# A change to a kernel

A Trainium2 kernel in Tile. Each change is traced through the code before it is run; then its result is given, and at the end why.

## The inputs

From the reference program:

~~~python
D_MODEL = 1024
BATCH = 1
SEQ = 1024
DEPTH = 2
S5_WIDTH = D_MODEL // 2
S5_GROUP = 16
S5_GROUPS = S5_WIDTH // S5_GROUP
S5_STATE = 64
DT_MIN = 0.001
DT_MAX = 0.1
HEAD_DIM = 64
N_Q_HEADS = 8
N_KV_HEADS = 2
Q_PER_KV = N_Q_HEADS // N_KV_HEADS
ATT_WIDTH = N_Q_HEADS * HEAD_DIM
KV_WIDTH = N_KV_HEADS * HEAD_DIM
WINDOW = 128
BLOCK = 128
NUM_BUCKETS = 32
MAX_DISTANCE = 128
D_FF = ((8 * D_MODEL // 3 + 255) // 256) * 256
RMS_EPS = 1e-6
NEG_INF = -1e30
IN_WIDTH = S5_WIDTH + ATT_WIDTH + 2 * KV_WIDTH + 2 * D_MODEL
kernel_name = "hybrid_s5_swa_gated_encoder"
_drawn_inputs = setup_inputs
def setup_inputs(seed: int = 0) -> dict:
    key = jax.random.key(seed)
    ks = jax.random.split(key, 24)
    f32 = jnp.float32
    nrm = lambda k, shape, s: jax.random.normal(k, shape, f32) * s
    G, P, H = S5_GROUPS, S5_STATE, S5_GROUP
    lam_im = jnp.broadcast_to(math.pi * jnp.arange(P, dtype=f32), (DEPTH, 2, G, P))
    return {
        "x": jax.random.normal(ks[0], (BATCH, SEQ, D_MODEL), f32),
        "norm1_g": 1.0 + nrm(ks[1], (DEPTH, D_MODEL), 0.02),
        "norm2_g": 1.0 + nrm(ks[2], (DEPTH, D_MODEL), 0.02),
        "final_g": 1.0 + nrm(ks[3], (D_MODEL,), 0.02),
        "w_in": nrm(ks[4], (DEPTH, D_MODEL, IN_WIDTH), D_MODEL ** -0.5),
        "s5_lambda_re": -0.5 + nrm(ks[5], (DEPTH, 2, G, P), 0.01),
        "s5_lambda_im": lam_im + nrm(ks[6], (DEPTH, 2, G, P), 0.01),
        "s5_log_dt": jax.random.uniform(ks[7], (DEPTH, 2, G), f32, math.log(DT_MIN), math.log(DT_MAX)),
        "s5_b_re": nrm(ks[8], (DEPTH, 2, G, P, H), (2 * H) ** -0.5),
        "s5_b_im": nrm(ks[9], (DEPTH, 2, G, P, H), (2 * H) ** -0.5),
        "s5_c_re": nrm(ks[10], (DEPTH, 2, G, H, P), P ** -0.5),
        "s5_c_im": nrm(ks[11], (DEPTH, 2, G, H, P), P ** -0.5),
        "s5_d": nrm(ks[12], (DEPTH, S5_WIDTH), 1.0),
        "s5_w_glu": nrm(ks[13], (DEPTH, S5_WIDTH, S5_WIDTH), S5_WIDTH ** -0.5),
        "attn_sink": nrm(ks[14], (DEPTH, N_Q_HEADS), 0.1),
        "rel_bias": nrm(ks[15], (NUM_BUCKETS, N_Q_HEADS), 0.1),
        "w_branch_a": nrm(ks[16], (DEPTH, S5_WIDTH, D_MODEL), S5_WIDTH ** -0.5),
        "w_branch_b": nrm(ks[17], (DEPTH, ATT_WIDTH, D_MODEL), ATT_WIDTH ** -0.5),
        "w_out": nrm(ks[18], (DEPTH, D_MODEL, D_MODEL), D_MODEL ** -0.5),
        "ffn_w_gate": nrm(ks[19], (DEPTH, D_MODEL, D_FF), D_MODEL ** -0.5),
        "ffn_w_up": nrm(ks[20], (DEPTH, D_MODEL, D_FF), D_MODEL ** -0.5),
        "ffn_w_down": nrm(ks[21], (DEPTH, D_FF, D_MODEL), D_FF ** -0.5),
    }
def setup_inputs(seed=0):
    import zlib
    import numpy as np
    out = dict(_drawn_inputs(seed))
    spreads = {}
    factors = {'norm1_g': 7.339,
     'norm2_g': 2.683,
     'final_g': 3.003,
     's5_lambda_re': 8.0,
     'attn_sink': 8.0,
     'rel_bias': 7.718}
    for name, (base, spread) in spreads.items():
        noise = np.random.default_rng([zlib.crc32(name.encode()), seed]).standard_normal(out[name].shape)
        drawn = base * np.exp(spread * noise) if base else spread * noise
        out[name] = __import__('jax').numpy.asarray(drawn.astype(out[name].dtype))
    for name, factor in factors.items():
        out[name] = (out[name] * factor).astype(out[name].dtype)
    return out
~~~

## The kernel

This version passes the check below. Parts that the changes do not touch are left out, as marked.

~~~python
import math
import numpy as np
import concourse.bass as bass
import concourse.tile as tile
from concourse import mybir
F32 = mybir.dt.float32
F32R = mybir.dt.float32r
I32 = mybir.dt.int32
AF = mybir.ActivationFunctionType
ALU = mybir.AluOpType
ADD, SUB, MUL = ALU.add, ALU.subtract, ALU.mult
PSUM = bass.MemoryType.PSUM
# ... lines 13 to 15 left out
DM = 1024
KT = DM // P
HC = 512
DEPTH = 2
NPAIR = 16
NFF = 22
# ... lines 22 to 27 left out
M_U, M_Q, M_K, M_V, M_GA, M_GB = 0, 4, 8, 9, 10, 18
# ... lines 29 to 40 left out
W_BUFS = 3
# ... lines 42 to 45 left out
    def __init__(self, src, n, slots=False):
        self.src, self.n, self.slots = src, n, slots
# ... lines 48 to 51 left out
        self.src = quad.src[0]
        self.hi = self.lo = None
class Quad:
    def __init__(self, src1, src2):
        self.src = (src1, src2)
        self.raw = [None, None]
        self.a, self.b, self.c, self.d, self.e = (QuadPart(self, k) for k in "abcde")
# ... lines 59 to 68 left out
class Trunk:
# ... lines 70 to 74 left out
    def A(self, name, dt=F32):
        return self.pa.tile([P, HC], dt, tag="a", name=name)
    def PS(self, name):
        return self.pp.tile([P, HC], F32, tag="p", name=name)
    def split(self, src, name):
        hi, lo = self.A(name + "h", F32R), self.A(name + "l", F32R)
        self.nc.scalar.copy(hi, src)
        self.nc.vector.tensor_tensor(lo, src, hi.bitcast(F32), SUB)
        return hi, lo
# ... lines 84 to 95 left out
    def quad_part(self, g):
        nc, V, q = self.nc, self.nc.vector, g.quad
        r1, r2 = q.raw
        lo, up = slice(0, HC), slice(HC, DM)
        if g.kind == "a":
            src = r1
        elif g.kind == "b":
            src = self.pw.tile([P, DM], F32, tag="sm", name="sm", bufs=1)
# ... lines 104 to 107 left out
        elif g.kind == "c":
            src = self.A("s3")
            V.tensor_tensor(src, r1[:, lo], r2[:, lo], SUB)
        else:
            src = r2[:, up] if g.kind == "d" else q.s4
# ... lines 113 to 118 left out
    def parts(self, g):
# ... lines 120 to 124 left out
        else:
            g.hi = self.pw.tile([P, DM], F32R, tag="whi", name="whi", bufs=W_BUFS)
            g.lo = self.pw.tile([P, DM], F32R, tag="wlo", name="wlo", bufs=W_BUFS)
        nc.scalar.copy(g.hi[:, :n], g.raw[:, :n])
        nc.vector.tensor_tensor(g.lo[:, :n], g.raw[:, :n], g.hi[:, :n].bitcast(F32), SUB)
    def chain(self, ps, g, off, xs, part=None):
# ... lines 131 to 140 left out
    def piece(self, ps, g, off, xs, start):
        from functools import partial
        mm = partial(self.nc.tensor.matmul, skip_group_check=not start)
        for k, (xh, xl) in enumerate(xs):
            s = off + k * P
            wh, wl = g.hi[:, s:s + P], g.lo[:, s:s + P]
            mm(ps, lhsT=wh, rhs=xh, start=start and k == 0, stop=False)
            mm(ps, lhsT=wh, rhs=xl, start=False, stop=False)
            mm(ps, lhsT=wl, rhs=xh, start=False, stop=k == len(xs) - 1)
# ... lines 150 to 153 left out
        for i, (_, gs) in enumerate(self.seq):
# ... lines 155 to 161 left out
        for i, (fn, gs) in enumerate(self.seq):
# ... lines 163 to 227 left out
    def bias_tile(self, head):
        b = self.A(f"bias{head}")
        src = bass.AP(tensor=self.brow.tensor, offset=self.brow.offset + head * HC, ap=[[1, P], [1, 384]])
        self.nc.sync.dma_start(b[:, 0:384], src)
        return b
    def square_acc(self, x, acc, first, eng=None):
# ... lines 234 to 251 left out
        V = Later(nc.vector)
# ... lines 253 to 255 left out
        for _ in range(3):
# ... lines 257 to 272 left out
    def normed(self, x, h, gi, name, out, keep=None):
        nc = self.nc
        ys = {}
        for m in range(KT + 1):
            if m < KT:
                ys[m] = self.A("y")
                nc.vector.scalar_tensor_tensor(ys[m], x(m), self.gains[:, gi, m:m + 1], self.r[h], MUL, MUL)
            if m:
                y = ys.pop(m - 1)
                out[m - 1] = self.split(y, name)
                if keep is not None:
# ... lines 284 to 286 left out
    def first_half(self, h):
        nc = self.nc
        xs = []
        for m in range(KT):
            x = self.A("x")
            nc.sync.dma_start(x, self.t["xt"][m, h])
            xs.append(x)
        return xs
    def first_pair(self, h, m, x):
        nc, g = self.nc, self.gains[:, 0, m:m + 1]
        hi, lo = self.A("xgh", F32R), self.A("xgl", F32R)
        nc.scalar.activation(hi, x, AF.Copy, scale=g)
        nc.vector.scalar_tensor_tensor(lo, x, g, hi.bitcast(F32), MUL, SUB)
        self.xg[h][m] = (hi, lo)
    def s5_scalars(self):
        nc = self.nc
        V = self.later = Later(nc.vector)
# ... lines 304 to 310 left out
        def tmp():
            return pool.pop()
        def exp(out, x):
# ... lines 314 to 317 left out
            V.tensor_scalar(k, k, MAGIC, None, SUB)
# ... lines 319 to 338 left out
        V.tensor_scalar(k, k, MAGIC, None, SUB)
# ... lines 340 to 353 left out
        V.tensor_scalar(r, r, MAGIC, None, SUB)
        V.tensor_tensor(k, k, r, SUB)
# ... lines 356 to 369 left out
        V.tensor_scalar(nr, ar, 1.0, None, SUB)
# ... lines 371 to 380 left out
        V.tensor_tensor(a, a, b, SUB)
        V.tensor_tensor(ci, a, den, MUL)
        self.keep = keep
        self.sp = [[[self.pd.tile([P, HC], F32, name=f"sp{l}_{q}_{k}") for k in range(3)] for q in range(NPAIR)]
                   for l in range(DEPTH)]
        self.ed = [[self.pd.tile([P, 240], F32, name=f"ed{l}_{q}") for q in range(4)] for l in range(DEPTH)]
    def cmul(self, outr, outi, xr, xi, yr, yi, t):
        V = self.nc.vector
        V.tensor_tensor(outr, xr, yr, MUL)
        V.tensor_tensor(t, xi, yi, MUL)
        V.tensor_tensor(outr, outr, t, SUB)
# ... lines 392 to 395 left out
    def steps(gen, n):
        return [(lambda: next(gen, None),) for _ in range(n)]
    def s5_layer_scalars(self, l):
        nc, V = self.nc, self.nc.vector
# ... lines 400 to 427 left out
        PB, PX, PC = self.A("PB"), self.A("PX"), self.A("PC")
        for ri, s in ((0, pr), (1, pi)):
            sv = s[:, 0:9 * D].rearrange("p (k d q) -> p d q k", d=2, q=NPAIR)
            vb, vx = (t.rearrange("p (d q j r) -> p d q j r", d=2, q=NPAIR, r=2) for t in (PB, PX))
            vc = PC.rearrange("p (r d q j) -> p r d q j", r=2, d=2, q=NPAIR)[:, ri]
            for d, b, c in ((0, sv[:, 0, :, 7::-1], sv[:, 0, :, 1:9]), (1, sv[:, 1, :, 0:8], sv[:, 1, :, 8:0:-1])):
                nc.scalar.copy(vb[:, d, :, :, ri], b)
                nc.scalar.activation(vx[:, d, :, :, 1 - ri], b, AF.Copy, scale=-1.0 if ri else 1.0)
                nc.scalar.copy(vc[:, d], c)
# ... lines 437 to 445 left out
        for tc_, ts_, kc, ks, lv in ((v(E2c), v(E2s), 5, 8, 4), (e1[:, 0], e1[:, 1], 6, 9, 2)):
            pc_, ps_ = K[:, kc, sl], K[:, ks, sl]
# ... lines 448 to 460 left out
        for c in range(2):
            nc.scalar.copy(ea[:, 0, :, c], e1[:, c])
            nc.scalar.activation(ea[:, 1, :, 1 - c], e1[:, c], AF.Copy, scale=-1.0 if c else 1.0)
        self.prep = dict(Br=Br, Bi=Bi, Cr=Cr, Ci=Ci, PB=PB, PX=PX, PC=PC, E2c=E2c, E2s=E2s, EA=EA)
    def s5_prep_items(self, l):
# ... lines 466 to 469 left out
        for q, g in enumerate(gens):
            run = self.steps(g, 4)
            out += run[0:2]
            cost += [2.1, 2.1]
            if len(pe) == PE_BEHIND:
                out.append(pe.pop(0))
                cost.append(0.3)
            out.append(run[2])
            cost.append(2.1 if l or q < TB_EARLY else 0)
            pe.append(run[3])
        return out + pe, cost + [0.3] * len(pe)
    def s5_table(self, l, q):
        nc, p = self.nc, self.prep
        S4 = [P, 2, 8, 16]
        TB, tmp = self.A("TB"), self.A("tt")
# ... lines 485 to 489 left out
        V = nc.vector
# ... lines 491 to 494 left out
        nc.scalar.copy(t[:, :, :, 64:], half)
# ... lines 496 to 498 left out
    def s5_table_early(self, l, q):
        self.nc.gpsimd.dma_start(self.sp[l][q][2], self.s5_table(l, q))
    def s5_prep_pair(self, l, q):
        nc, V, p = self.nc, self.nc.vector, self.prep
# ... lines 503 to 505 left out
        sp = self.sp[l][q]
# ... lines 507 to 520 left out
        if q % 4 == 0:
# ... lines 522 to 524 left out
            for r, src in ((0, p["Br"]), (1, p["Bi"])):
                sv = src.rearrange("p (d q h) -> p q d h", d=2, q=NPAIR)[:, q:q + 4]
                for g in range(2):
                    nc.scalar.copy(bd[64 * g:64 * g + 64, r, g], sv[64 * g:64 * g + 64])
# ... lines 529 to 539 left out
        V.tensor_tensor(o[:, :, 1], o[:, :, 1], t1, SUB)
        for g in range(2):
            dst = bass.AP(tensor=sp[1].tensor, offset=sp[1].offset + g * 256, ap=[[HC, 64], [64 * HC, 2], [1, 256]])
# ... lines 543 to 547 left out
        ps = self.PS("pswb")
# ... lines 549 to 552 left out
        nc.scalar.copy(WBT, ps)
        nc.gpsimd.dma_start(sp[0], WBT)
# ... lines 555 to 558 left out
        self.taps.append((BD.rearrange("p (q d r m) -> p q d r m", q=4, d=2, r=2)[:, i],
                          CA.rearrange("p (r d c) -> p d r c", d=2, r=2), cc))
        if i == 3:
            self.psE = self.PS("psE")
            for d, dst, win in ((1, slice(0, 112), slice(16, 128)), (0, slice(128, 240), slice(0, 112))):
                for r in range(2):
                    for k, (bd, ca, _) in enumerate(self.taps):
                        nc.tensor.matmul(self.psE[32 * k:32 * k + 32, dst], lhsT=bd[:, d, r], rhs=ca[:, d, r, win],
                                         start=r == 0, stop=r == 1)
            for n, (d, r) in enumerate(((0, 0), (0, 1), (1, 0), (1, 1))):
                for k, (bd, _, cc) in enumerate(self.taps):
                    nc.tensor.matmul(self.psE[32 * k:32 * k + 32, 112:128], lhsT=bd[:, d, r], rhs=cc[r][:, d],
                                     start=n == 0, stop=n == 3)
        if i == 3:
            es = self.A("es")
            nc.scalar.copy(es[:, 0:240], self.psE[:, 0:240])
            qq = l * 4 + q // 4
            V.scalar_tensor_tensor(es[:, 112:128], self.m16, self.s5d[:, qq:qq + 1], es[:, 112:128], MUL, ADD)
            nc.gpsimd.dma_start(self.ed[l][q // 4], es[:, 0:240])
# ... lines 578 to 585 stand in the diff
        def half(h):
            def run(part=None):
                if part != 1:
                    st[h] = self.PS(f"pj{m}")
                self.chain(st[h], g, 0, (xs or self.hn)[h], part)
                if apart is None and part != 0:
                    done(h, st[h])
            return run
        if apart is not None:
            apart.extend([(lambda: done(0, st[0]),), (lambda: done(1, st[1]),)])
# ... lines 596 to 599 left out
    def natural(self, ps, h, dst, scale=1.0, rev=False, r=None):
        pv = ps.rearrange("p (j n) -> p j n", j=4)
        for T in range(2):
            o = dst[T][:, ::-1] if rev else dst[T]
            o = o.rearrange("p (n j) -> p j n", j=8)[:, 4 * h:4 * h + 4]
            w = slice(64 * T, 64 * T + 64)
            if r is None:
# ... lines 607 to 610 left out
    def tile_kv(self, l, m, store, xs=None):
        def done(h, ps):
            if h == 0:
                store.extend([self.A("kv0"), self.A("kv1")])
            self.natural(ps, h, store, r=xs and self.r)
        return self.proj(l, m, done, xs)
    def key_tiles(self, kn, kv, T):
        kk = self.kt[kv, T] = self.A(f"kk{kv}{T}")
        for o in (slice(0, 64), slice(64, 128)):
            self.nc.scalar.copy(kk[o], kn[T][64 * kv:64 * kv + 64])
    def value_tiles(self, vn):
        nc = self.nc
        for T in range(2):
            pt = self.PS("vt")
            for b in range(4):
                nc.tensor.transpose(pt[:, b * P:(b + 1) * P], vn[T][:, b * P:(b + 1) * P], self.ident)
            self.vt.append(self.A("vt"))
            nc.scalar.copy(self.vt[T], pt)
    def tile_q(self, l, i, xs=None):
        st = {}
        def done(h, ps):
            if h == 0:
                st["qn"] = [self.A("qn0"), self.A("qn1")]
            qn = st["qn"]
            self.natural(ps, h, qn, 0.125, rev=True, r=xs and self.r)
            if h == 0:
                return
            for T in range(2):
                self.qt[i, T] = qn[T]
        return self.proj(l, M_Q + i, done, xs)
    def tile_u(self, l, i):
        nc = self.nc
        def done(h, ps):
            u = self.A("u")
            nc.scalar.copy(u, ps)
            nc.gpsimd.dma_start(self.ud[i][:, 4 * h:4 * h + 4, :], u.rearrange("p (j n) -> p j n", j=4))
        return self.proj(l, M_U + i, done)
    def tile_gate(self, l, m0, i, store):
        nc = self.nc
        def done(h, ps):
            th = self.A(f"th{h}")
            nc.scalar.activation(th, ps, AF.Tanh, scale=0.5)
            store[i, h] = self.pd.tile([P, HC], F32, name=f"g{l}_{m0}_{i}_{h}")
            nc.gpsimd.dma_start(store[i, h], th)
        return self.proj(l, m0 + i, done)
    def att_scores(self, l, kv, b):
        nc, V = self.nc, self.nc.vector
        k0, k1 = max(b - 1, 0), min(b + 2, 8)
        n = (k1 - k0) * P
# ... lines 660 to 664 left out
        spans = [(a, min(k1, (a // 4 + 1) * 4)) for a in range(k0, k1) if a == k0 or a % 4 == 0]
        for i in range(2):
            pss = [self.PS("s") for _ in range(2)]
            q = self.qt[2 * kv + i, Tq]
            for a, e in spans:
                for j, ps in enumerate(pss):
                    r = slice(64 * j, 64 * j + 64)
                    nc.tensor.matmul(ps[:, (a - k0) * P:(e - k0) * P], lhsT=q[r, (3 - oq) * P:(4 - oq) * P],
                                     rhs=self.kt[kv, a // 4][r, (a % 4) * P:(a % 4 + e - a) * P], start=a == k0, stop=e == k1)
            for j, ps in enumerate(pss):
                h = 2 * i + j
                hd = 4 * kv + h
# ... lines 677 to 679 left out
                ex.append(x)
# ... lines 681 to 683 left out
        V.tensor_tensor(es, nm, self.sink[:, l, 4 * kv:4 * kv + 4], ADD)
        nc.scalar.activation(es, es, AF.Exp)
        return ex, k0, k1, sm
    def att_scale(self, l, kv, ex, k0, k1, sm):
        nc, V = self.nc, self.nc.vector
        n = (k1 - k0) * P
# ... lines 690 to 694 left out
    def att_transpose(self, ex, k0, k1):
        nc = self.nc
        out = []
        for k in range(k1 - k0):
            ps = self.PS("pt")
            for h in range(4):
                nc.tensor.transpose(ps[:, h * P:(h + 1) * P], ex[h][:, k * P:(k + 1) * P], self.ident)
            out.append(self.A("p"))
            nc.scalar.copy(out[k], ps)
        return out
    def att_values(self, kv, b, pt, k0, k1):
        nc = self.nc
        ps = self.PS("pv")
        n = k1 - k0
        for k in range(n):
            vb = k0 + k
            v = self.vt[vb // 4][:, vb % 4 * P + 64 * kv:vb % 4 * P + 64 * kv + 64]
# ... lines 712 to 715 left out
        T, o = divmod(b, 4)
        if o == 0:
            for i in range(2):
                self.yb[2 * kv + i, T] = self.A(f"yb{kv}{i}")
        for i in range(2):
            nc.vector.tensor_copy(self.yb[2 * kv + i, T][:, (3 - o) * P:(4 - o) * P], ps[:, i * P:(i + 1) * P])
    def att_pairs(self, kv):
        nc = self.nc
        for i in range(2):
            kt = 2 * kv + i
            for h in range(2):
                hi, lo = self.A(f"ybh{kt}", F32R), self.A(f"ybl{kt}", F32R)
                for T in range(2):
                    s = self.yb[kt, T][:, ::-1].rearrange("p (n j) -> p j n", j=8)[:, 4 * h:4 * h + 4]
                    w = slice(64 * T, 64 * T + 64)
                    ho = hi.rearrange("p (j n) -> p j n", j=4)[:, :, w]
                    lw = lo.rearrange("p (j n) -> p j n", j=4)[:, :, w]
                    nc.scalar.copy(ho, s)
                    nc.vector.tensor_tensor(lw, s, ho.bitcast(F32), SUB)
                self.ybp[h][kt] = (hi, lo)
    def bias_load(self, kv):
        for h in range(4 * kv, 4 * kv + 4):
# ... lines 738 to 744 stand in the diff
            self.att_scale(l, u // 8, *stage[u])
        def transpose(u):
            ex, k0, k1, _ = stage[u]
            stage[u] = (self.att_transpose(ex, k0, k1), k0, k1)
        def values(u):
            self.att_values(u // 8, u % 8, *stage.pop(u))
        taken = 0
        for i in range(18):
            want = min(len(fill), round(per * (i + 1)) + max(0, i - 15))
            self.add(fill[taken:want])
            taken = max(taken, want)
            if i < 16:
                self.item(lambda u=i: scores(u))
            if l == 0 and 0 <= i - 1 < TB_MID - TB_EARLY:
                self.item(lambda q=TB_EARLY + i - 1: self.s5_table_early(0, q))
            if 0 <= i - 2 < 16:
                self.item(lambda u=i - 2: values(u))
            if 0 <= i - 1 < 16:
                self.item(lambda u=i - 1: transpose(u))
            if i < 16:
                self.item(lambda u=i: scale(u))
# ... lines 766 to 772 stand in the diff
        nc = self.nc
        st = {}
        for k, nm in enumerate(("wbt", "ca", "tb")):
            if l == 0 and k == 2 and q >= TB_MID:
                st[nm] = self.s5_table(l, q)
                continue
            st[nm] = self.A("s5" + nm)
            nc.sync.dma_start(st[nm], self.sp[l][q][k])
        uk = self.A("s5uk")
        m, o = divmod(q, 4)
        ut = self.ud[m]
        src = bass.AP(tensor=ut.tensor, offset=ut.offset + 32 * o * 1024, ap=[[128, P], [16 * 1024, 2], [1, P]])
        nc.sync.dma_start(uk[:, 0:256].rearrange("p (g n) -> p g n", g=2), src)
        ed = self.ed[l][m]
        for g in range(2):
            src = bass.AP(tensor=ed.tensor, offset=ed.offset + (32 * o + 16 * g) * 240 + 112,
                          ap=[[240, 16], [-16, 8], [1, 128]])
            nc.sync.dma_start(uk[:, 256 + g * P:256 + (g + 1) * P], src)
        st["uk"] = uk
        return st
    def s5_states(self, l, q, st):
        nc, V = self.nc, self.nc.vector
        ps = self.PS("s5x")
# ... lines 796 to 814 left out
        V.tensor_tensor(av[:, :, 1], av[:, :, 1], bv[:, :, 1], SUB)
# ... lines 816 to 826 left out
        V.tensor_tensor(Sv[:, :, 0], Sv[:, :, 0], bv[:, :, 0], SUB)
        V.tensor_tensor(Sv[:, :, 1], Sv[:, :, 1], bv[:, :, 1], ADD)
        SG = self.A("s5sg")
        for g in range(2):
            for r in range(2):
                nc.scalar.copy(SG[64 * r:64 * r + 64, g * 256:(g + 1) * 256].rearrange("p (d n) -> p d n", d=2),
                               Sv[64 * g:64 * g + 64, :, r])
        st["S"] = SG
    def s5_output(self, l, i, st):
        nc = self.nc
        ys = self.PS("s5y")
        for k in range(2):
# ... lines 839 to 841 left out
            for g in range(2):
                y = ys[:, (2 * g + k) * P:(2 * g + k + 1) * P]
# ... lines 844 to 848 left out
        nc.scalar.activation(t, ys, AF.Square, scale=math.sqrt(0.044715))
        for k in range(2):
            st.pop(2 * i + k)
        st["y", i] = ys, t
    def s5_gelu(self, i, st):
        nc, V = self.nc, self.nc.vector
        ys, t = st["y", i]
        w = self.A("s5w")
        V.scalar_tensor_tensor(w, t, 1.0, ys, ADD, MUL)
        nc.scalar.activation(t, w, AF.Tanh, scale=math.sqrt(2.0 / math.pi))
    def s5_store(self, i, st):
        nc = self.nc
        ys, t = st.pop(("y", i))
        m, o = divmod(2 * i, 4)
        zt = self.zd[m]
        nc.vector.scalar_tensor_tensor(t, t, 1.0, ys, ADD, MUL)
# ... lines 865 to 876 left out
    def s5_items(self, l, fill, per):
        st = self.s5_st
        fill = list(fill)
        taken = [0]
        N = NPAIR // 2
        def filler(x):
            want = max(taken[0], min(len(fill), round(per * x)))
            self.add(fill[taken[0]:want])
            taken[0] = want
        def load(q):
            st[q] = self.s5_load(l, q)
        for i in range(N + 4 - S5_LEAD):
            j, o = i + S5_LEAD - 1, i + S5_LEAD - 3
            on, out, end, more = S5_LEAD <= j < N, 0 <= o < N, 0 <= o - 1 < N, j + 1 < N
            if end:
                self.item(lambda i=o - 1: self.s5_store(i, st))
            if out:
                self.item(lambda i=o: self.s5_output(l, i, st))
            if on:
                self.item(lambda q=2 * j: self.s5_states(l, q, st[q]))
            if more:
                self.item(lambda q=2 * j + 2: load(q))
            filler(i + 0.5)
            if on:
                self.item(lambda q=2 * j + 1: self.s5_states(l, q, st[q]))
            if out:
                self.item(lambda i=o: self.s5_gelu(i, st))
            if more:
                self.item(lambda q=2 * j + 3: load(q))
            filler(i + 1)
        return fill[taken[0]:]
    def pair_weights(self, name, l, i):
        return Granule(self.t[name][l, i].rearrange("p m k c -> p (m k c)"), DM)
    def branch_items(self, l, name, xs, ths, done):
# ... lines 911 to 913 left out
        def fetch(k):
            if k < 16 and k not in ld:
                ld[k] = [self.A("thr") for _ in ths]
                for t, th in zip(ld[k], ths):
                    self.nc.sync.dma_start(t, th[order[k]])
        gs = [self.pair_weights(name, l, i) for i in range(4)]
        for k, (m, h) in enumerate(order):
            def run(k=k, m=m, h=h, g=gs[m // 2]):
                for j in range(k, k + 3):
                    fetch(j)
                ps = self.PS("br")
                self.chain(ps, g, (m % 2) * HC, xs(h))
                done(m, h, ps, *ld.pop(k))
            out.append((run, gs[m // 2]))
        return out
    def glu_items(self, l):
        nc, V = self.nc, self.nc.vector
# ... lines 931 to 938 left out
        def pairs(k):
            for h in range(2):
                zp[h][k] = self.split(z[k, h], f"zp{k}")
        def run(h, m):
            ps = self.PS("glu")
            self.chain(ps, gs[m // 2], (m % 2) * HC, zp[h])
            t = self.A("gt")
            nc.scalar.activation(t, ps, AF.Tanh, scale=0.25)
            V.scalar_tensor_tensor(t, t, 1.0, z[m, h], ADD, MUL)
            hi, lo = self.A(f"yah{m}", F32R), self.A(f"yal{m}", F32R)
            nc.scalar.activation(hi, t, AF.Copy, scale=0.25)
            V.scalar_tensor_tensor(lo, t, 0.25, hi.bitcast(F32), MUL, SUB)
            self.ya[h][m] = (hi, lo)
        for h in range(2):
            for m in range(4):
                out.append((lambda h=h, m=m: run(h, m), gs[m // 2]))
# ... lines 955 to 960 stand in the diff
        self.acc = [None, None]
        self.hn2 = [[None] * KT, [None] * KT]
        src = self.t["xt"] if l == 0 else self.hs
        pst = {}
        def run(m, h, g, part=None):
            if part != 1:
                x = self.h2[m, h] = self.A("h2")
                nc.sync.dma_start(x, src[m, h])
                pst[m, h] = self.PS("wo")
            ps, x = pst[m, h], self.h2[m, h]
            self.chain(ps, g, 0, self.mg[h], part)
            if part == 0:
                return
            V.tensor_tensor(x, x, ps, ADD)
            nc.gpsimd.dma_start(self.hs[m, h], x)
            if m == 0:
                self.acc[h] = self.A(f"sqb{h}")
            self.square_acc(x, self.acc[h], m == 0)
# ... lines 979 to 981 left out
        items = [((lambda part=None, m=m, h=h: run(m, h, gs[m], part)), gs[m]) for m, h in order]
        return items
    def norm_parts(self, h, name, gi=None, x=None, dst=None, keep=None):
        st = {}
        def apply():
            if "gen" not in st:
                dst()[h] = [None] * KT
                st["gen"] = self.normed(x, h, gi, name, dst()[h], keep)
            next(st["gen"], None)
        return [(lambda: st.__setitem__(0, self.rstd_a(self.acc[h])),),
                (lambda: self.r.__setitem__(h, self.rstd_b(st[0], f"{name}{h}")),)] + [(apply,)] * 4
    @staticmethod
    def halves(run):
        return [(lambda: run[0](0),) + run[1:], (lambda: run[0](1),) + run[1:]]
    def ffn_items(self, l, fill, head):
        nc, V = self.nc, self.nc.vector
# ... lines 998 to 1001 left out
        early = quads < 4
        ys = {} if early else None
        hx = {}
        def gate(f, h, g, st, part=None):
            if part != 1:
                st[h, "g"] = self.PS("fg")
            self.chain(st[h, "g"], g, 0, self.hn2[h], part)
# ... lines 1009 to 1011 left out
        def up(f, h, g, st, part=None):
            if part != 1:
                st[h, "u"] = self.PS("fu")
            self.chain(st[h, "u"], g, 0, self.hn2[h], part)
        def up_out(f, h, st):
# ... lines 1017 to 1019 left out
            ff[h][f] = self.split(s, f"ff{f % 6}")
        def down(gi, m, h, g):
            f0, n = groups[gi]
            if gi < last:
                ps = self.PS("dn")
                self.chain(ps, g, 0, [ff[h][f] for f in range(f0, f0 + n)])
                t = self.A("dx")
                nc.scalar.copy(t, ps)
# ... lines 1028 to 1030 left out
            for at in orders[gi][k:k + 3]:
                if at not in hx:
                    hx[at] = self.A("h2")
                    nc.sync.dma_start(hx[at], self.hs[at])
            self.h2[m, h] = hx.pop((m, h))
            ps = self.PS("dn")
            self.chain(ps, g, 0, [ff[h][f] for f in range(f0, f0 + n)])
            x = self.h2[m, h]
            V.tensor_tensor(x, x, ps, ADD)
            if m == 0:
                self.acc[h] = self.A(f"sqc{h}")
            self.square_acc(x, self.acc[h], m == 0)
            if l == 0:
                nc.gpsimd.dma_start(self.hs[m, h], x)
        n0, n1 = (self.norm_parts(h, "rf", 2 * l + 1, lambda m, h=h: self.h2[m, h], lambda: self.hn2, ys) for h in range(2))
        main = []
# ... lines 1047 to 1082 stand in the diff
            def second():
                b["u2"] = self.A("qu")
                V.tensor_tensor(b["u2"], b["p1"], b["y"], ADD)
            def gate0():
                b["s0"] = self.A("ts")
                nc.scalar.activation(b["s0"], b["x"], AF.Tanh, scale=0.5)
            def third():
                V.tensor_tensor(b["p1"], b["p1"], b["y"], ADD)
                b["c22"] = self.A("qc")
                V.tensor_tensor(b["c22"], b["p1"], b["v"], ADD)
            def half0():
                s = b["s0"]
                V.scalar_tensor_tensor(s, s, 1.0, b["x"], ADD, MUL)
                V.tensor_tensor(b["p1"], b["p1"], b["w"], ADD)
                V.scalar_tensor_tensor(s, b["p1"], 0.5, s, MUL, MUL)
                ff[0][f] = self.split(s, "ffa")
            def gate1():
                V.tensor_tensor(b["u2"], b["u2"], b["v"], ADD)
                b["s1"] = self.A("ts")
                nc.scalar.activation(b["s1"], b["u2"], AF.Tanh, scale=0.5)
            def half1():
                s = b["s1"]
                V.scalar_tensor_tensor(s, s, 1.0, b["u2"], ADD, MUL)
                V.scalar_tensor_tensor(s, b["c22"], 0.5, s, MUL, MUL)
                ff[1][f] = self.split(s, "ffb")
            return p, [(fn,) for fn in (first, second, gate0, third, half0, gate1, half1)]
        for f in range(min(NFF, quads)):
            gg = Granule(self.t["w_gate"][l, f].rearrange("p k c -> p (k c)"), DM)
            gu = Granule(self.t["w_up"][l, f].rearrange("p k c -> p (k c)"), DM)
# ... lines 1112 to 1116 left out
            blocks.append((G, go, U, uo))
        made = {f: quad_items(f) for f in range(quads, NFF)}
        orders = {}
        for gi, (f0, n) in enumerate(groups):
            for f in range(f0, f0 + n):
                if f in made:
                    p, e = made[f]
# ... lines 1124 to 1126 left out
                    if f + 1 < f0 + n:
                        main += [made[f + 1][0][0]]
# ... lines 1129 to 1131 left out
                if f == 0:
                    G1, go1, U1, uo1 = blocks[1]
                    a, b, c = (self.halves(x) for x in head[-3:])
                    g, u = self.halves(G[0]), self.halves(U[0])
                    main += head[:-3] + [a[0], n0[0], a[1], b[0], n0[1], n0[2], b[1], n0[3], c[0], n0[4], n0[5], c[1],
                                         g[0], n1[0], g[1], go[0], u[0], n1[1], n1[2], u[1], n1[3], n1[4], G1[0], n1[5],
# ... lines 1138 to 1142 left out
            if gi == last:
                def start_next():
                    self.acc = [None, None]
                main.append((start_next,))
# ... lines 1147 to 1151 left out
            if f0 + n == quads:
                if early:
                    extra = [(lambda j=j: sums(j),) for j in range(4)] + \
                            [(lambda j=j, k=k: sum_pairs(j, k),) for k in (1, 0, 2, 3) for j in range(4)]
                else:
                    extra = [it for j in range(4) for it in
                             [(lambda j=j: sums(j),)] + [(lambda j=j, k=k: sum_pairs(j, k),) for k in (1, 0, 2, 3)]]
                w = 4 if early else 12
# ... lines 1160 to 1163 left out
        if fill:
            a = len(head) + 12
            b = fill_end
            main = main[:a] + self.mix(main[a:b], *fill) + main[b:]
        return main
    def build(self):
        nc, V = self.nc, self.nc.vector
        self.hs = self.pd.tile([KT, 2, P, HC], F32, name="hs")
        self.hn = [[None] * KT, [None] * KT]
        self.acc, self.r = [None, None], [None, None]
        xs = {}
        self.xg = [[None] * KT, [None] * KT]
        self.gains = self.pc.tile([P, 5, KT], F32, name="gains")
        def square(h, m):
            if m == 0:
                self.acc[h] = self.A(f"sqa{h}")
            self.square_acc(xs[h][m], self.acc[h], m == 0)
        def start():
# ... lines 1182 to 1184 left out
            xs[0] = self.first_half(0)
            self.fetch_to(2)
            xs[1] = self.first_half(1)
# ... lines 1188 to 1190 left out
            for h in range(2):
                self.ahead(h + 1)
                for m in range(KT):
                    self.first_pair(h, m, xs[h][m])
        self.item(start)
        tail = []
        for l in range(DEPTH):
# ... lines 1198 to 1205 left out
            kn, vn = [], []
            first = None if l else self.xg
            kc, ke = self.two(self.tile_kv, l, M_K, kn, first)
            vc, ve = self.two(self.tile_kv, l, M_V, vn, first)
            qc, qe = self.two(self.tile_q, l, 0, first)
            q1 = self.tile_q(l, 1, first)
            keys = [(lambda kn=kn, kv=kv, T=T: self.key_tiles(kn, kv, T),) for kv in range(2) for T in range(2)]
            vals = (lambda vn=vn: self.value_tiles(vn),)
            bias0 = (lambda: self.bias_load(0),)
            pairs = [(lambda: self.att_pairs(0),), (lambda: self.att_pairs(1),)]
            us = [it for i in range(4) for it in self.tile_u(l, i)]
            q23 = self.tile_q(l, 2) + self.tile_q(l, 3)
# ... lines 1218 to 1224 stand in the diff
            for k, (ld, sts) in enumerate(zip(loads, states)):
                a = 18 - 2 * S5_LEAD + k
                tail_items.setdefault(a - 2, []).append(ld)
                tail_items.setdefault(a, []).append(sts)
            if l == 0:
                nsink = (lambda: V.tensor_scalar(self.nsink, self.sink, -1.0, None, MUL),)
                scal = [(lambda: self.later.issue(10),)] * 3 + [(lambda: self.later.issue(len(self.later.calls)),)]
                def squares(h):
                    for m in range(KT):
# ... lines 1234 to 1236 left out
                self.add([(start_layer,), kc[0], vc[0], sq[0], kc[1], n0[0], sq[1], vc[1], n0[1], ke[0], ve[0], n1[0], n0[2],
                          qc[0], n1[1], n0[3], ke[1], ve[1], qe[0], n0[4], qc[1], n0[5], n1[2], qe[1], q1[0], n1[3], scal[0],
                          n1[4], scal[1], q1[1], n1[5], scal[2], nsink])
                self.strict = range(len(self.seq))
                prep, cost = self.s5_prep_items(0)
                mixed = self.mix(us + gb, scal[3:] + prep, [1] + cost)
                b0, b1 = self.steps(self.bias_rows(), 2)
                mixed = mixed[:14] + [b0] + mixed[14:20] + [b1] + mixed[20:]
                self.add(mixed[:-12] + keys[:2] + mixed[-12:-6] + [vals] + mixed[-6:-2] + [bias0] + mixed[-2:])
# ... lines 1246 to 1257 stand in the diff
            def done_a(m, h, ps, t, b):
                V.scalar_tensor_tensor(b, b, 1.0, self.mb.pop((m, h)), ADD, MUL)
                V.scalar_tensor_tensor(t, t, 1.0, ps, ADD, MUL)
                V.tensor_tensor(t, t, b, ADD)
                hi, lo = self.A(f"mgh{m}", F32R), self.A(f"mgl{m}", F32R)
                nc.scalar.activation(hi, t, AF.Copy, scale=0.5)
                V.scalar_tensor_tensor(lo, t, 0.5, hi.bitcast(F32), MUL, SUB)
                self.mg[h][m] = (hi, lo)
            bb = self.branch_items(l, "w_br_b", lambda h: self.ybp[h], (), done_b)
            ba = self.branch_items(l, "w_br_a", lambda h: self.ya[h], (ta, tb), done_a)
            early, split, glu = self.glu_items(l)
# ... lines 1269 to 1275 stand in the diff
            left = left[n:]
            if l == 0:
                rest = left + ba
            else:
                rest = left + [it for p in zip(bb, ba) for it in p]
            self.add(rest)
            ffn = self.ffn_items(l, self.s5_prep_items(1) if l == 0 else None, self.w_out_items(l))
            if l == 0:
                tail = ffn[-16:]
                self.add(ffn[:-16])
            else:
                self.add(ffn[:-8])
                ends = [self.norm_parts(0, "rz"), self.norm_parts(1, "rz")]
                self.add(ffn[-8:-6] + [ends[0][0]] + ffn[-6:-5] + [ends[0][1]] + ffn[-5:-4] + [(lambda: self.finish(0),)] +
                         ffn[-4:] + list(ends[1][:2]) + [(lambda: self.finish(1),)])
    def two(self, make, *args):
        self.apart = []
        c = make(*args)
        e = self.apart
        self.apart = None
        return c, e
    @staticmethod
    def mix(a, b, costs=None):
        costs = costs or [1] * len(b)
        total, out, t, done = sum(costs), [], 0, 0
        for i, it in enumerate(a):
            out.append(it)
            while t < len(b) and done + costs[t] / 2 <= total * (i + 1) / len(a):
                done += costs[t]
                out.append(b[t])
# ... lines 1306 to 1309 left out
        nc, V = self.nc, self.nc.vector
# ... lines 1311 to 1314 left out
def trunk(tc, t):
    from contextlib import ExitStack
    with ExitStack() as s:
        pc = s.enter_context(tc.tile_pool(name="pc", bufs=1))
        pm = s.enter_context(tc.tile_pool(name="pm", bufs=1))
        pw = s.enter_context(tc.tile_pool(name="pw", bufs=1))
        pa = s.enter_context(tc.tile_pool(name="pa", bufs=N_SLOTS))
        pp = s.enter_context(tc.tile_pool(name="pp", bufs=8, space=PSUM))
        pd = s.enter_context(tc.tile_pool(name="pd", bufs=1, space=DRAM))
# ... lines 1324 to 1331 left out
def _constants():
# ... lines 1333 to 1335 left out
    onehot = np.zeros((32, HC), np.float32)
    mask = np.full((8, HC), NEG, np.float32)
    for i in range(HC):
# ... lines 1339 to 1343 left out
def _layout(a):
# ... lines 1345 to 1355 left out
    x = f["x"].reshape(P, 8, DM).transpose(2, 1, 0).reshape(KT, P, 2, HC).transpose(0, 2, 1, 3)
# ... lines 1357 to 1360 left out
    s5b = np.stack([pair(f[k]).reshape(DEPTH, P, HC) for k in ("s5_b_re", "s5_b_im")], axis=1)
    s5c = np.stack([pair(f[k].transpose(0, 1, 2, 4, 3)).reshape(DEPTH, P, HC) for k in ("s5_c_re", "s5_c_im")], axis=1)
    out = {
        "xt": x,
        "gains": gains.reshape(5, KT, P).transpose(2, 0, 1),
        "w_in": cols(f["w_in"], KT, 26),
# ... lines 1367 to 1370 left out
        "w_gate": cols(f["ffn_w_gate"], KT, NFF),
        "w_up": cols(f["ffn_w_up"], KT, NFF),
        "w_down": cols(f["ffn_w_down"], NFF, KT),
        "s5p": s5p, "s5b": s5b, "s5c": s5c,
        "s5d": f["s5_d"].reshape(DEPTH * 4, P).T,
# ... lines 1376 to 1380 left out
def kernel(**inputs):
# ... lines 1382 to 1388 left out
    t["out"] = nc.dram_tensor("out", (KT, 2, P, HC), F32, kind="ExternalOutput").ap()
# ... lines 1390 to 1395 left out
~~~

## The check

Each version is built for the chip and then run in the instruction-level simulator with its race detector on. The run must end, and the outputs must be finite and agree with the reference within bounds. A version can fail by a data race, a semaphore race, a deadlock, NaN or inf, wrong values, a read of memory that it has not written, or a refusal by the build. The simulator fills memory that was never written with NaN and refuses most reads of bytes that still belong to an earlier tile. Tile gives a tile its slot at its first write; tiles of one tag take their slots in the order in which the code first writes them, while other ready work may be reordered; a deadlock over slots is found when the kernel is built. The race detector takes semaphore waits and drains, with what follows from them, as order. Queue order serves between TensorE's matmuls and transposes, except in the row-tile case below; on another engine it does not order a compute instruction's write after an earlier compute instruction's read, whatever the distance. It also counts as data races, when nothing orders them, two engines on one PSUM bank and 32-partition quadrant, reads included; two matmuls from different row tiles of one tiling mode into one bank and quadrant; and two Pool instructions in which different Q7 cores both read or both write the same 16 partitions, the cores being counted from each operand's start partition. A wait on an engine's compute instruction covers its earlier compute instructions. Most reads of SBUF or PSUM bytes last written under another tensor's name are refused, padding included.

## Change 1, to the kernel above

~~~diff
--- before.py
+++ after.py
@@ -578,8 +578,11 @@
         yield
     def w_in(self, l, m):
         return Granule(self.t["w_in"][l, m].rearrange("p k c -> p (k c)"), DM)
-    apart = None
+    apart = grab = None
     def proj(self, l, m, done, xs=None):
+        if self.grab is not None:
+            self.grab.append((m, done))
+            return []
         g = self.w_in(l, m)
         apart = self.apart
         st = {}
@@ -738,7 +741,7 @@
             self.bias[h] = self.bias_tile(h)
     def attention_items(self, l, keys, q23, fill, per, tail):
         stage = {}
-        fill = (list(fill[:2]) if l else []) + q23 + list(fill[2 if l else 0:])
+        fill = q23 + list(fill)
         def scores(u):
             stage[u] = self.att_scores(l, u // 8, u % 8)
         def scale(u):
@@ -766,7 +769,7 @@
             if i == 6:
                 self.item(lambda: self.bias_load(1))
             self.add(tail.get(i, []))
-            if i in (5, 7):
+            if i in (5, 7) and keys[-1]:
                 self.add([keys[(i - 1) // 2]])
         return fill[taken:]
     def s5_load(self, l, q):
@@ -955,6 +958,75 @@
         early = [(lambda k=k: prep(k),) for k in range(4)]
         split = [(lambda k=k: pairs(k),) for k in range(4)]
         return early, split, out
+    def sums(self, T, ys, pairs, j):
+        V = self.nc.vector
+        at = ((j, 0), (j, 1), (j + 4, 0), (j + 4, 1))
+        if ys is not None:
+            y11, y12, y21, y22 = (ys.pop(a) for a in at)
+        else:
+            y11, y12, y21, y22 = (self.A("y") for _ in at)
+            for y, (m, h) in zip((y11, y12, y21, y22), at):
+                hi, lo = pairs[h][m]
+                V.tensor_tensor(y, hi.bitcast(F32), lo.bitcast(F32), ADD)
+        V.tensor_tensor(y11, y12, y11, SUB)
+        V.tensor_tensor(y12, y22, y12, SUB)
+        V.tensor_tensor(y22, y22, y11, SUB)
+        V.tensor_tensor(y21, y21, y22, SUB)
+        for k, y in enumerate((y11, y22, y12, y21)):
+            T[k][j] = (y, None)
+    def sum_pairs(self, T, j, k):
+        T[k][j] = self.split(T[k][j][0], f"tt{k}")
+    def quad_products(self, src1, src2, pairs, T):
+        q = Quad(*(s.rearrange("p k c -> p (k c)") for s in (src1, src2)))
+        b = {}
+        def product(bank, g, off, xs, start):
+            def run():
+                if start:
+                    b[bank] = self.PS(f"q{bank}")
+                self.piece(b[bank], g, off, xs(), start)
+            return (run, g)
+        B = lambda h, a: lambda: pairs()[h][a:a + 4]
+        return [product("x", q.a, 0, B(0, 0), True), product("y", q.b, HC, lambda: T[1], True),
+                product("v", q.b, 0, lambda: T[0], True), product("x", q.a, HC, B(0, 4), False),
+                product("y", q.c, 0, lambda: T[2], False), product("w", q.d, 0, lambda: T[3], True),
+                product("v", q.e, 0, B(1, 4), False)], b
+    def linear_quads(self, l, made, T):
+        nc, V = self.nc, self.nc.vector
+        self.grab = tiles = []
+        for f in made:
+            f()
+        self.grab = None
+        out, nxt = [], []
+        for (m1, done1), (m2, done2) in zip(tiles[::2], tiles[1::2]):
+            p, b = self.quad_products(self.t["w_in"][l, m1], self.t["w_in"][l, m2], lambda: self.hn, T)
+            def first(b=b):
+                b["p1"] = self.A("qp")
+                nc.scalar.copy(b["p1"], b["x"])
+            def second(b=b):
+                b["u2"] = self.A("qu")
+                V.tensor_tensor(b["u2"], b["p1"], b["y"], ADD)
+            def out11(b=b, done=done1):
+                done(0, b["x"])
+            def sum22(b=b):
+                V.tensor_tensor(b["p1"], b["p1"], b["y"], ADD)
+                b["c22"] = self.A("qc")
+                V.tensor_tensor(b["c22"], b["p1"], b["v"], ADD)
+            def out2(b=b, done=done2):
+                V.tensor_tensor(b["p1"], b["p1"], b["w"], ADD)
+                done(0, b["p1"])
+                done(1, b["c22"])
+            def out12(b=b, done=done1):
+                V.tensor_tensor(b["u2"], b["u2"], b["v"], ADD)
+                done(1, b["u2"])
+            nxt.append((p, [(fn,) for fn in (first, second, out11, sum22, out2, out12)]))
+        for k, (p, e) in enumerate(nxt):
+            if k == 0:
+                out.append(p[0])
+            out += [p[1], e[0], p[2], e[1], p[3], p[4], e[2], p[5], e[3]]
+            if k + 1 < len(nxt):
+                out.append(nxt[k + 1][0][0])
+            out += [e[4], p[6], e[5]]
+        return out
     def w_out_items(self, l):
         nc, V = self.nc, self.nc.vector
         self.h2 = {}
@@ -1047,36 +1119,11 @@
         blocks = []
         T = [[None] * 4 for _ in range(4)]
         def sums(j):
-            at = ((j, 0), (j, 1), (j + 4, 0), (j + 4, 1))
-            if early:
-                y11, y12, y21, y22 = (ys.pop(a) for a in at)
-            else:
-                y11, y12, y21, y22 = (self.A("y") for _ in at)
-                for y, (m, h) in zip((y11, y12, y21, y22), at):
-                    hi, lo = self.hn2[h][m]
-                    V.tensor_tensor(y, hi.bitcast(F32), lo.bitcast(F32), ADD)
-            V.tensor_tensor(y11, y12, y11, SUB)
-            V.tensor_tensor(y12, y22, y12, SUB)
-            V.tensor_tensor(y22, y22, y11, SUB)
-            V.tensor_tensor(y21, y21, y22, SUB)
-            for k, y in enumerate((y11, y22, y12, y21)):
-                T[k][j] = (y, None)
+            self.sums(T, ys, self.hn2, j)
         def sum_pairs(j, k):
-            T[k][j] = self.split(T[k][j][0], f"tt{k}")
+            self.sum_pairs(T, j, k)
         def quad_items(f):
-            q = Quad(self.t["w_gate"][l, f].rearrange("p k c -> p (k c)"), self.t["w_up"][l, f].rearrange("p k c -> p (k c)"))
-            b = {}
-            def product(bank, g, off, xs, start):
-                def run():
-                    if start:
-                        b[bank] = self.PS(f"q{bank}")
-                    self.piece(b[bank], g, off, xs(), start)
-                return (run, g)
-            B = lambda h, a: lambda: self.hn2[h][a:a + 4]
-            p = [product("x", q.a, 0, B(0, 0), True), product("y", q.b, HC, lambda: T[1], True),
-                 product("v", q.b, 0, lambda: T[0], True), product("x", q.a, HC, B(0, 4), False),
-                 product("y", q.c, 0, lambda: T[2], False), product("w", q.d, 0, lambda: T[3], True),
-                 product("v", q.e, 0, B(1, 4), False)]
+            p, b = self.quad_products(self.t["w_gate"][l, f], self.t["w_up"][l, f], lambda: self.hn2, T)
             def first():
                 b["p1"] = self.A("qp")
                 nc.scalar.copy(b["p1"], b["x"])
@@ -1218,7 +1265,9 @@
             gb = [it for i in range(8) for it in self.tile_gate(l, M_GB, i, tb)]
             ga = [it for i in range(8) for it in self.tile_gate(l, M_GA, i, ta)]
             src = (lambda m, h: xs[h][m]) if l == 0 else (lambda m, h: self.h2[m, h])
-            n0, n1 = (self.norm_parts(h, "ra", 2 * l, lambda m, h=h, src=src: src(m, h), lambda: self.hn) for h in range(2))
+            ys, T = {}, [[None] * 4 for _ in range(4)]
+            n0, n1 = (self.norm_parts(h, "ra", 2 * l, lambda m, h=h, src=src: src(m, h), lambda: self.hn, ys if l else None)
+                      for h in range(2))
             v1, v2 = self.halves(vc[0])
             loads, states = self.s5_head(l)
             tail_items = {11: pairs[:1] if l == 0 else []}
@@ -1246,12 +1295,20 @@
                 left = self.attention_items(l, keys, q23, ga, 0.6, tail_items)
                 self.add(pairs[1:])
             else:
-                k1, k2 = self.halves(kc[0])
+                s = [(lambda j=j, T=T, ys=ys: self.sums(T, ys, self.hn, j),) for j in range(4)]
+                sp = [[(lambda j=j, k=k, T=T: self.sum_pairs(T, j, k),) for j in range(4)] for k in range(4)]
+                kn, vn = [], []
+                keys = [(lambda kn=kn, kv=kv, t=t: self.key_tiles(kn, kv, t),) for kv in range(2) for t in range(2)]
+                vals = (lambda vn=vn: self.value_tiles(vn),)
+                us = self.linear_quads(l, [lambda i=i: self.tile_u(l, i) for i in range(4)], T)
+                kvq = self.linear_quads(l, [lambda: self.tile_kv(l, M_K, kn), lambda: self.tile_kv(l, M_V, vn),
+                                            lambda: self.tile_q(l, 0), lambda: self.tile_q(l, 1)], T)
+                a, c = (self.halves(x) for x in (gb[0], gb[2]))
                 self.add(tail[:-6] + [n0[0]] + tail[-6:-4] + [n0[1], n0[2], tail[-4], n0[3], tail[-3], n0[4], tail[-2], n0[5],
                                                               tail[-1], (start_layer,)] +
-                         [k1, n1[0], k2, v1, n1[1], n1[2], v2, n1[3], n1[4], n1[5], qc[0], ke[0], ve[0], qe[0], kc[1], ke[1],
-                          vc[1], ve[1]] + keys[:2] + [qc[1], qe[1], vals, bias0] + q1 + us[:2])
-                left = self.attention_items(l, keys, q23, us[2:] + gb + ga, 1, tail_items)
+                         [a[0], n1[0], a[1], c[0], n1[1], n1[2], c[1], n1[3], n1[4], n1[5], gb[4], *s[:2], gb[1], *s[2:], *sp[1],
+                          gb[3], *sp[0], gb[5], *sp[2], *sp[3]] + us + kvq[:15] + keys + kvq[15:17] + [vals] + kvq[17:] + [bias0])
+                left = self.attention_items(l, [None] * 4, q23, gb[6:] + ga, 0.9, tail_items)
             def done_b(m, h, ps):
                 self.mb[m, h] = self.A("mb")
                 nc.scalar.copy(self.mb[m, h], ps)
@@ -1269,7 +1326,7 @@
             if l == 0:
                 left = self.s5_items(l, left + bb, 2.2)
             else:
-                left = self.s5_items(l, left, 2)
+                left = self.s5_items(l, left, 1)
             n = min(4, len(left))
             self.add(early[:3] + split[:3] + left[:n // 2] + early[3:] + (pairs[:1] if l else []) + left[n // 2:n] + split[3:] +
                      (self.mix(glu, pairs[1:]) if l else glu))
~~~

### Trace

1. The hunks, in order.
   - `proj` gains a `grab` mode that records `(m, done)` and returns `[]`.
   - `attention_items` always builds `fill = q23 + list(fill)`. Its key items are skipped when `keys[-1]` is falsy.
   - `sums`, `sum_pairs` and `quad_products` become methods. `linear_quads` is new and uses A tiles "qp", "qu", "qc" and banks qx, qy, qv, qw.
   - The FFN calls the shared methods.
   - Layer 1's norm gets `ys` as `keep`, which adds 16 kept "a" tiles.
   - Layer 1 issues six gate items, sums, splits, four quads, keys and values, then attention at 0.9. `s5_items` drops from 2 to 1.

2. `grab`. `linear_quads` sets `self.grab = tiles = []`, calls each maker, then resets it to None. Could a maker fail on the empty list? `tile_u`, `tile_kv` and `tile_q` each end in `return self.proj(...)`, and nothing indexes the result. Tiles pair as (u0,u1), (u2,u3), (K,V), (Q0,Q1). The earlier `us`, `kc`, `vc`, `qc` and `q1` items of layer 1 are never added, so none of those tiles is computed twice. K and V stores are fresh lists bound as defaults in the new `keys` and `vals`.

3. Algebra of one quad. List order is p0, p1, e0, p2, e1, p3, p4, e2, p5, e3, next p0, e4, p6, e5.
   - p0 puts W1·B(0,0:4) in x, and e0 copies it to p1.
   - p1 starts y with b·T[1]. e1 forms u2 = p1 + y before p4 adds to y.
   - p3 completes x, so e2 passes the full tile m1, h=0.
   - p4 completes y. e3 makes p1 += y and c22 = p1 + v, while v holds only p2.
   - e4 adds w for tile m2, h=0. p6 then extends v, and e5 gives u2 + v for tile m1, h=1.
   
   The FFN uses the same four results: x and u2+v as gate, p1+w and c22 as up. The assignments `done1(0,x)`, `done2(0,p1)`, `done2(1,c22)` and `done1(1,u2)` match halves and tiles.

4. Could the next quad's p0 overwrite `b["x"]`? Each quad has its own `b`, bound as a default, and `self.PS` makes a new tile. Live banks there are x' with y, v, w: x was last read at e2. At most five of eight are held. Banks are whole tiles, so a group start clears only its own bank's written-bits, as the Trainium skill's PSUM page describes for the zero region. p3 adds with `start=False` where p0 set the bits; e0's read in between comes after p0's last matmul, which has `stop=True`.

5. Operands of `done`. Now `ps` may be an SBUF tile ("qp", "qc", "qu"). `tile_u` uses `nc.scalar.copy(u, ps)`, legal from SBUF or PSUM. `natural` slices only free columns; its engine lines for `r is None` are left out. `tile_kv` calls done(0) before done(1) for K (e2, e5) and V (both in e4), so `store.extend` runs first. `tile_q` also creates qn at h=0 and publishes qt at h=1.

6. Slices of `kvq`. The first quad's pass adds 14 items, the next quad's p0 among them, and the second's adds 12, so 26 in all. `kvq[:15]` ends with the second quad's p1. Index 13 is the first quad's e5, which writes kn half 1; index 11 wrote both halves of vn. Keys follow at once, all four. `kvq[15:17]` is e0' and p2', then vals. Both reads have complete writers. Passing `[None] * 4` skips the adds at i = 5 and 7; layer 0 still passes real keys.

7. Norm results and T. `a[0]` follows n0[5], and `a`, `c` are gb[0] and gb[2], both h=0. gb[4] is h=0. gb[1], gb[3] and gb[5] are h=1 and come after n1[5]. Sums 0 and 1 also come after n1[5], so all `ys` should be there. The line that fills `keep` is left out; `ys.pop(a)` with keys `(j, h)` and `(j+4, h)` is what the FFN used. Pairs 1, 0, 2, 3 are all split before `us`. `lambda: self.hn` reads at issue.

8. Weight buffers. Gate granules go g0, g1, g2, g0, g1, g2: three live against `W_BUFS = 3`. The removed sequence was k, v, q, k, v, then q again, also three. A fourth granule's split waits for gb[1], which needs nothing from that granule. Between quads the next "a" part stands before "e", as the FFN adds `made[f + 1][0][0]`. The fetch code is left out. Going from us to kvq, a follows e, which demands less.

9. Slots of tag "a". Is there a cycle over slots? hn pairs take 32. The 16 ys turn into 32 T tiles, making 64. Near kvq index 13: kn 2, vn 2, and qp, qu, qc give 71, plus what the quads' weight parts take from tag "a", s3 and possibly s4 among them. At keys, T[1] has lost its last reader (p1'), freeing 8: 56 + 4 + 4 = 64 plus a few. After p2', T[0] frees 8 more before vt 2 and qn 4. `N_SLOTS` is left out, so the limit cannot be compared. FFN quads also need three quarters of hn2 (24) plus 32 T plus the group's ff pairs, each pair two tiles per half, so demand of comparable size already exists. This remains the open risk.

10. During the norm: h2 tiles drain as hn and ys grow. After n1[5] there are 48 plus leftovers, less than step 9's peak.

11. Attention fill. q23 has four items. At i=4, `round(0.9*5)` is 4, so qt[2] and qt[3] exist long before unit 8. Fill is 4+10+16 = 30. At i=17 want is round(16.2)+2 = 18, leaving 12 gate items. All `ud` writes now precede the S5 loads. `s5_items` takes about one per trip, and what is left joins `left[:n // 2]`, `left[n // 2:n]` and `rest = left + ...` ahead of `ba`. Thus `th[order[k]]` finds every store entry.

12. FFN refactor. `self.sums(T, ys, self.hn2, j)` tests `ys is not None`, equal to `early` by `ys = {} if early else None`. Products and splits keep their formulas. New vector ops in `linear_quads` read at most one PSUM operand each (`p1` is SBUF, `y`, `v`, `w` PSUM), so the two-PSUM-input limit is kept. `u2`, `p1` and `c22` are written in full before being read.

13. Accuracy: differences of weights and activations are formed in fp32 and split into hi/lo pairs, giving a few extra roundings. Scores in layer 1 are sharpened by the 7.339 gain, but fp32-level error stays small.

14. Nothing printed fails. The riskiest new reads are keys and values from kn and vn, closed by e5 at index 13 and e4 at index 11 standing inside `kvq[:15]`. Slot pressure (71 and a few) against an unseen `N_SLOTS` is the remaining doubt, and it would appear as a deadlock at build. The forecast is a pass.

Verdict before the run: it passes the check (chance of passing: 80 in 100).

### Result

The version passed the check. It also gave the right result on a Trainium2 chip.

## Why change 1 passed

A near version read memory that it had not written, or went out of bounds:

~~~text
RuntimeError: Attempt to read data for sbuf tensor kv0_13200 (id: 2081) accessed memory that's potentially conflicting with
  - wls_12955 (line 76, 
~~~

From that version to this one:

~~~diff
--- before.py
+++ after.py
@@ -1308,5 +1308,5 @@
                                                               tail[-1], (start_layer,)] +
                          [a[0], n1[0], a[1], c[0], n1[1], n1[2], c[1], n1[3], n1[4], n1[5], gb[4], *s[:2], gb[1], *s[2:], *sp[1],
-                          gb[3], *sp[0], gb[5], *sp[2], *sp[3]] + us + kvq[:13] + keys + [vals] + kvq[13:] + [bias0])
+                          gb[3], *sp[0], gb[5], *sp[2], *sp[3]] + us + kvq[:15] + keys + kvq[15:17] + [vals] + kvq[17:] + [bias0])
                 left = self.attention_items(l, [None] * 4, q23, gb[6:] + ga, 0.9, tail_items)
             def done_b(m, h, ps):
~~~

The easiest place to break is the read of `kn` in `key_tiles`. `linear_quads` writes the two halves of a quad's first tile far apart: `out11` calls `done(0, b["x"])` and `out12` calls `done(1, b["u2"])`. Each half fills only four of every eight columns of both K tiles through `natural`. Counting `kvq` from 0, `out2` is 11, `p[6]` is 12, `out12` is 13 and the next quad's `p[1]` is 14.

`kvq[:15] + keys` therefore places the keys after `out12`. V is the second tile of the pair, so `out2` at 11 has written both its halves before `vals`.

The near version had `kvq[:13] + keys`, which stops at `p[6]`. Its keys copied `kn` with the h=1 columns unwritten, in a slot that an earlier tile had used. The message reports that: a read of `kv0_13200` over bytes of `wls_12955`. This `kv0` is K's: V was complete there, and layer 0's order is the same in both versions. The deciding rule is the checker's: most reads of bytes still belonging to an earlier tile are refused, the copy in `key_tiles` among them. The code order satisfies it, because Tile tracks dependencies from accesses in the order written and cannot make a read wait for a write issued later.

The trace in hindsight. The forecast was right. Step 6 decided it: the indices 11 and 13, the 26 items and the contents of `kvq[15:17]` all recount correctly. Step 4 is false at "Live banks there are x' with y, v, w": `sum22` is y's last reader and stands before the next quad's p0, so only x', v and w are live. Its conclusion stands. Steps 8 and 9 rested on the left-out fetch code and `N_SLOTS`, step 7 on the left-out `keep` line, and step 13 on an estimate. The result settles these for this version: the slots suffice, no deadlock arises and the values are within bounds. The chip run also gave the right result.

To carry over. When separate tile computations are merged so that their outputs complete at different items of one list, count the slice indices and check that the item writing the last part of each output precedes its first reader.
